# A change to a kernel

A Trainium2 kernel in Tile. Each change is traced through the code before it is run; then its result is given, and at the end why.

## The inputs

From the reference program:

~~~python
D_MODEL = 1024
BATCH = 1
SEQ = 1024
DEPTH = 1
PLE_DIM = 256
CONV_HEADS = 8
CONV_HEAD_DIM = 64
CONV_WIDTH = CONV_HEADS * CONV_HEAD_DIM
CONV_K = 3
MLA_HEADS = 8
Q_LORA = 256
KV_LORA = 128
QK_NOPE = 64
QK_ROPE = 32
V_HEAD = 64
MLA_WIDTH = MLA_HEADS * V_HEAD
D_MIX = CONV_WIDTH + MLA_WIDTH
D_IN = 3 * CONV_WIDTH + Q_LORA + KV_LORA + QK_ROPE
D_FF = 2816
FFN_CONV_K = 3
Q_BLOCK = 128
ROPE_THETA = 10000.0
EPS = 1e-6
kernel_name = "hybrid_shortconv_mla_convffn_ple"
_first_inputs = setup_inputs
_narrow_inputs = setup_inputs
~~~

The reference program's inputs, by name, type and shape:

~~~text
x: float32 [1, 1024, 1024]
p: float32 [1, 1, 1024, 256]
norm_mix_g: float32 [1, 1024]
w_in: float32 [1, 1024, 1952]
conv_w: float32 [1, 3, 512]
q_norm_g: float32 [1, 256]
w_uq: float32 [1, 256, 768]
kv_norm_g: float32 [1, 128]
w_ukv: float32 [1, 128, 1024]
w_o: float32 [1, 1024, 1024]
norm_ffn_g: float32 [1, 1024]
w_up: float32 [1, 1024, 5632]
ffn_conv_w: float32 [1, 3, 5632]
ffn_conv_b: float32 [1, 5632]
w_down: float32 [1, 2816, 1024]
ple_norm_g: float32 [1, 1024]
w_ple_gate: float32 [1, 1024, 1024]
w_ple_proj: float32 [1, 256, 1024]
final_norm_g: float32 [1024]
~~~

## The kernel

This version passes the check below. Parts that the changes do not touch are left out, as marked.

~~~python
from contextlib import ExitStack
import concourse.bass as bass
import concourse.tile as tile
from concourse import mybir
from concourse._compat import with_exitstack
F32 = mybir.dt.float32
FR = mybir.dt.float32r
I32 = mybir.dt.int32
AF = mybir.ActivationFunctionType
ALU = mybir.AluOpType
AX = mybir.AxisListType
P = 128
S = 1024
D = 1024
H = 8
NC_ = D // P
NFF = 22
EPS = 1e-6
SCALE = 96.0 ** -0.5
DGROUPS = [3, 3, 3, 2]
POOLW = 256
ACTN = (0, 3, 6)
V_MIX, V_FFN, V_PLE, V_FIN, V_Q, V_KV, V_CW, V_FW, V_FB = 0, 8, 16, 24, 32, 34, 35, 47, 179
NV = 223
U_CONV, U_OC, U_OM, U_UP, U_GATE, U_PROJ = 0, 12, 16, 20, 64, 72
@with_exitstack
def tile_block(ctx, tc, xT, pT, wlat, wun, wdn, wuq, wukv, vecs, cst, out):
    nc = tc.nc
    mm = nc.tensor.matmul
    act = nc.scalar.activation
    tt = nc.vector.tensor_tensor
    ptt = nc.gpsimd.tensor_tensor
    stt = nc.vector.scalar_tensor_tensor
    ctx.enter_context(tc.manual_schedule(engines={mybir.EngineType.PE}))
    def pool(name, side, bufs=1):
        st = ExitStack()
        p = st.enter_context(tc.tile_pool(name=name, bufs=bufs, side=side, reuse_waits="tile"))
        return p, st.close
    const, const_done = pool("const", "left")
    wp, wp_done = pool("wp", "left", 2)
    tmp, tmp_done = pool("tmp", "left", 4)
    pst = ExitStack()
    ps = pst.enter_context(tc.tile_pool(name="ps", bufs=2, space=bass.MemoryType.PSUM, reuse_waits="tile"))
    ps_done = pst.close
    dram = ctx.enter_context(tc.tile_pool(name="dram", bufs=1, space=bass.MemoryType.DRAM))
    f = lambda t: t.bitcast(F32)
    HALF = [slice(0, 512), slice(512, 1024)]
    tpool = [tmp]
    def ft(dt=F32, shape=None):
        return tpool[0].tile(shape or [P, S], dt, name="tmp")
    def big():
        return ps.tile([P, S], F32, name="big")
    smallf = [lambda: ps.tile([P, 512], F32, name="small", bufs=4)]
    def small():
        return smallf[0]()
    def halves(p):
        return [p[:, s] for s in HALF]
    def pieces(acc):
        if isinstance(acc, list):
            return [(acc[i], HALF[i]) for i in range(2)]
        return [(acc, slice(0, S))]
    clock = [0.0]
    later = []
    def defer(us, fn):
        later.append((clock[0] + us, len(later), fn))
    def tick(us):
        clock[0] += us
        while True:
            due = [x for x in later if x[0] <= clock[0]]
            if not due:
                return
            x = min(due)
            later.remove(x)
            x[2]()
    def flush():
        while later:
            x = min(later)
            later.remove(x)
            x[2]()
    vec = const.tile([P, NV], F32, name="vec")
    nc.scalar.dma_start(out=vec, in_=vecs)
    ident = const.tile([P, P], F32, name="ident")
    ones = const.tile([P, 1], F32, name="ones")
    nc.vector.memset(ones, 1.0)
    eps = const.tile([P, 1], F32, name="eps")
    nc.vector.memset(eps, EPS)
    warm = const.tile([P, 1], F32, name="warm")
    act(out=warm, in_=eps, func=AF.Copy)
    onesr = const.tile([P, P], FR, name="onesr")
    nc.vector.memset(f(onesr), 1.0)
    def vc(i):
        return vec[:, i:i + 1]
    def load_raw(src, n=1024, eng=None):
        raw = wp.tile([P, n], F32, name="wraw", bufs=3)
        (eng or nc.sync).dma_start(out=raw, in_=src)
        return raw
    def load_unit(src, n=1024):
        raw = load_raw(src, n)
        wh = wp.tile([P, n], FR, name="whi")
        wl = wp.tile([P, n], FR, name="wlo")
        act(out=wh, in_=raw, func=AF.Copy)
        ptt(out=wl, in0=raw, in1=f(wh), op=ALU.subtract)
        return wh, wl
    def gemm(acc, wh, wl, xh, xl, first, last, sl=HALF, more=False):
        hv = acc if isinstance(acc, list) else halves(acc)
        for p, s in zip(hv, sl):
            mm(p, wh, xh[:, s], start=first, stop=False, skip_group_check=more)
        for p, s in zip(hv, sl):
            mm(p, wh, xl[:, s], start=False, stop=False, skip_group_check=more)
        for p, s in zip(hv, sl):
            mm(p, wl, xh[:, s], start=False, stop=last, skip_group_check=more)
        tick(0.00127 * sum(x.stop - x.start for x in sl))
    def blocks(acc, w, base, xh, xl, ks, n):
        for k in ks:
            c = slice((base + k) * P, (base + k) * P + P)
            gemm(acc, w[0][:, c], w[1][:, c], xh[k], xl[k], k == 0, k == n - 1)
    def unit_gemm(u, xh, xl, acc=None):
        w = load_unit(wun[u])
        acc = acc or big()
        blocks(acc, w, 0, xh, xl, range(8), 8)
        return acc
    def rsqrt(y, v, t):
        ts = nc.vector.tensor_scalar
        yi = y.bitcast(I32)
        ts(out=yi, in0=v.bitcast(I32), scalar1=1, scalar2=None, op0=ALU.logical_shift_right)
        ts(out=yi, in0=yi, scalar1=-1.0, scalar2=float(0x5F3759DF), op0=ALU.mult, op1=ALU.add)
        for _ in range(3):
            act(out=t, in_=y, func=AF.Square)
            stt(out=t, in0=t, scalar=-0.5, in1=v, op0=ALU.mult, op1=ALU.mult)
            stt(out=y, in0=t, scalar=1.5, in1=y, op0=ALU.add, op1=ALU.mult)
    def rbc(ss, dim, r, wait, then, gap=0.5, sh=None, sl=None):
        n = ss.shape[1]
        sh = sh or ft(FR)[:, 0:n]
        sl = sl or ft(FR)[:, 0:n]
        nc.vector.tensor_copy(out=sh, in_=ss)
        tt(out=sl, in0=ss, in1=f(sh), op=ALU.subtract)
        q = ft()[:, 0:n]
        parts = [slice(c, min(c + 512, n)) for c in range(0, n, 512)]
        def part(i):
            s = parts[i]
            p = small()[:, 0:s.stop - s.start]
            mm(p, onesr, sh[:, s], start=True, stop=False)
            mm(p, onesr, sl[:, s], start=False, stop=True)
            act(out=ss[:, s], in_=p, func=AF.Identity, scale=1.0 / dim, bias=eps)
            rsqrt(r[:, s], ss[:, s], q[:, s])
            if i + 1 < len(parts):
                defer(gap, lambda: part(i + 1))
            else:
                then(r)
        defer(wait, lambda: part(0))
    def rbc_last(sums, dim, then):
        n = sums[0].shape[1] // P
        p8 = small()
        for t in range(n):
            for i, ss in enumerate(sums):
                mm(p8[:, t:t + 1], ss[:, t * P:t * P + P], ones, start=i == 0, stop=i == len(sums) - 1)
        v, y, t = [const.tile([P, n], F32, name=m) for m in ("rv", "ry", "rt")]
        nc.vector.tensor_scalar(out=v, in0=p8[:, 0:n], scalar1=1.0 / dim, scalar2=EPS, op0=ALU.mult, op1=ALU.add)
        act(out=t, in_=v, func=AF.Sqrt)
        nc.vector.reciprocal(out=y, in_=t)
        stt(out=t, in0=y, scalar=-0.5, in1=y, op0=ALU.mult, op1=ALU.mult)
        tt(out=t, in0=t, in1=v, op=ALU.mult)
        stt(out=y, in0=t, scalar=1.5, in1=y, op0=ALU.add, op1=ALU.mult)
        p = small()[:, 0:n * P]
        for t in range(n):
            mm(p[:, t * P:t * P + P], y[:, t:t + 1].to_broadcast([P, P]), ident, start=True, stop=True)
        then(p)
    def conv3(src, w, bias):
        t = ft()
        if bias is None:
            act(out=t, in_=src, func=AF.Copy, scale=vc(w + 1))
        else:
            act(out=t, in_=src, func=AF.Identity, scale=vc(w + 1), bias=vc(bias))
        stt(out=t[:, 1:S], in0=src[:, 0:S - 1], scalar=vc(w), in1=t[:, 1:S], op0=ALU.mult, op1=ALU.add)
        stt(out=t[:, 0:S - 1], in0=src[:, 1:S], scalar=vc(w + 2), in1=t[:, 0:S - 1], op0=ALU.mult, op1=ALU.add)
        return t
    def split(src, hi, lo, eng=None):
        nc.scalar.copy(out=hi, in_=src)
        (eng or nc.gpsimd).tensor_tensor(out=lo, in0=src, in1=f(hi), op=ALU.subtract)
    def split_gain(x, g, hi, lo):
        act(out=hi, in_=x, func=AF.Copy, scale=g)
        stt(out=lo, in0=x, scalar=g, in1=f(hi), op0=ALU.mult, op1=ALU.subtract)
    def square_acc(ss, x, first, eng=None):
        if first:
            act(out=ss, in_=x, func=AF.Square)
        else:
            q = ft()[:, 0:x.shape[1]]
            act(out=q, in_=x, func=AF.Square)
            (eng or nc.gpsimd).tensor_tensor(out=ss, in0=ss, in1=q, op=ALU.add)
    def times(out_, acc, b):
        for p, s in pieces(acc):
            tt(out=out_[:, s], in0=p, in1=b[:, s], op=ALU.mult)
    latp, lat_done = pool("latp", "left")
    hp, h_done = pool("hp", "right")
    rawp, raw_done = pool("rawp", "right")
    qh = [latp.tile([P, S], FR, name=f"qh{i}") for i in range(2)]
    ql = [latp.tile([P, S], FR, name=f"ql{i}") for i in range(2)]
    kvh = latp.tile([P, S], FR, name="kvh")
    kvl = latp.tile([P, S], FR, name="kvl")
    T = latp.tile([P, S], F32, name="ropet")
    kth = [latp.tile([P, S], FR, name=f"kth{i}") for i in range(3)]
    ktl = [latp.tile([P, S], FR, name=f"ktl{i}") for i in range(3)]
    hh = [hp.tile([P, S], FR, name=f"hh{c}") for c in range(NC_)]
    hl = [hp.tile([P, S], FR, name=f"hl{c}") for c in range(NC_)]
    ss = rawp.tile([P, S], F32, name="ss")
# ... lines 206 to 208 left out
    for c in range(NC_):
        raw = load_raw(wlat[c], 448)
# ... lines 211 to 218 left out
        wh = wp.tile([P, 512], FR, name="whi")
        wl = wp.tile([P, 384], FR, name="wlo")
# ... lines 221 to 229 left out
        tt(out=wl, in0=raw[:, 0:384], in1=f(wh)[:, 0:384], op=ALU.subtract)
        tt(out=wh[:, 384:448], in0=raw[:, 384:448], in1=f(wh)[:, 448:512], op=ALU.subtract)
# ... lines 232 to 242 left out
    rawq = [rawp.tile([P, S], F32, name=f"rawq{i}") for i in range(2)]
    rawkv = rawp.tile([P, S], F32, name="rawkv")
    rawkr = rawp.tile([P, S], F32, name="rawkr")
    nc.vector.tensor_copy(out=rawq[0], in_=pq[0])
    nc.scalar.copy(out=rawq[1], in_=pq[1])
# ... lines 248 to 250 left out
        nc.scalar.copy(out=rawkv[:, s], in_=pkv[h])
        nc.scalar.copy(out=krt[64:128, s], in_=pkr[h][0:64])
        tt(out=rawkr[64:128, s], in0=pkr[h][64:128], in1=krt[64:128, s], op=ALU.add)
    def lat_norm(rows, dim, g, his, los):
        for i, t in enumerate(rows):
            square_acc(ss, t, i == 0)
        def then(r):
            for i, t in enumerate(rows):
                stt(out=t, in0=t, scalar=vc(g + i), in1=r, op0=ALU.mult, op1=ALU.mult)
                split(t, his[i], los[i])
        r = rawp.tile([P, S], F32, name="rbc")
        defer(14.0, lambda: rbc(ss, dim, r, 6.0, then, sh=kth[1], sl=kth[2]))
    r1 = [None]
    def lat_q():
        for t in rawq:
            ptt(out=t, in0=t, in1=r1[0], op=ALU.mult)
        lat_norm(rawq, 256, V_Q, qh, ql)
    def lat_kv():
        ptt(out=rawkv, in0=rawkv, in1=r1[0], op=ALU.mult)
        lat_norm([rawkv], 128, V_KV, [kvh], [kvl])
    def k_split(b, r, c, src):
        act(out=kth[b][r, c], in_=src, func=AF.Copy, scale=SCALE)
        stt(out=ktl[b][r, c], in0=src, scalar=SCALE, in1=f(kth[b])[r, c], op0=ALU.mult, op1=ALU.subtract)
    def lat_kr():
        tt(out=rawkr[64:128], in0=rawkr[64:128], in1=r1[0][64:128], op=ALU.mult)
        tt(out=rawkr[64:128], in0=rawkr[64:128], in1=T[64:128], op=ALU.mult)
        sw = ft()
        nc.scalar.copy(out=sw[64:96], in_=rawkr[96:128])
        nc.scalar.copy(out=sw[96:128], in_=rawkr[64:96])
        tt(out=sw[64:128], in0=sw[64:128], in1=rawkr[64:128], op=ALU.add)
        k_split(0, slice(64, 128), slice(0, S), sw[64:128])
        for i in range(1, 3):
            nc.vector.tensor_copy(out=kth[i][64:128], in_=f(kth[0])[64:128])
            nc.vector.tensor_copy(out=ktl[i][64:128], in_=f(ktl[0])[64:128])
    def set_r1(r):
        r1[0] = r
        defer(10, lat_q)
        defer(42, lat_kv)
        defer(80, lat_kr)
    rbc(ss, D, hp.tile([P, S], F32, name="rbc"), 6.0, set_r1)
    ycp, yc_done = pool("ycp", "left")
    yh, yl = [], []
    for b in range(4):
        pc = unit_gemm(U_CONV + 3 * b, hh, hl)
        t0 = ft()
        times(t0, pc, r1[0])
        pg = unit_gemm(U_CONV + 3 * b + 1, hh, hl)
        ptt(out=t0, in0=t0, in1=r1[0], op=ALU.mult)
        tt(out=t0, in0=pg, in1=t0, op=ALU.mult)
        t1 = conv3(t0, V_CW + 3 * b, None)
        ptt(out=t1, in0=t1, in1=r1[0], op=ALU.mult)
        pb = unit_gemm(U_CONV + 3 * b + 2, hh, hl)
        tt(out=t1, in0=pb, in1=t1, op=ALU.mult)
        a = ycp.tile([P, S], FR, name=f"ych{b}")
        z = ycp.tile([P, S], FR, name=f"ycl{b}")
# ... lines 306 to 313 left out
    YH = [yp.tile([P, S], FR, name=f"ymh{i}") for i in range(4)]
    YL = [yp.tile([P, S], FR, name=f"yml{i}") for i in range(4)]
    V = [atp.tile([P, H, P], FR, name=f"v{k}") for k in range(8)]
    kwh = atp.tile([P, 512], FR, name="kwh")
    kwl = atp.tile([P, 512], FR, name="kwl")
    raw = load_raw(wukv)
    vwh = atp.tile([P, 512], FR, name="vwh")
    vwl = atp.tile([P, 512], FR, name="vwl")
    nc.scalar.copy(out=vwh, in_=raw[:, 512:1024])
    ptt(out=vwl, in0=raw[:, 512:1024], in1=f(vwh), op=ALU.subtract)
    nc.scalar.copy(out=kwh, in_=raw[:, 0:512])
    ptt(out=kwl, in0=raw[:, 0:512], in1=f(kwh), op=ALU.subtract)
    def v_chunk(k):
        c = slice(k * P, k * P + P)
        p = small()
        mm(p, kvh[:, c], vwh, start=True, stop=False)
        mm(p, kvh[:, c], vwl, start=False, stop=False)
        mm(p, kvl[:, c], vwh, start=False, stop=True)
        p3 = p.rearrange("p (h v) -> p h v", v=64)
        nc.scalar.copy(out=V[k][:, :, 0:64], in_=p3)
        tt(out=V[k][:, :, 64:128], in0=p3, in1=f(V[k])[:, :, 0:64], op=ALU.subtract)
        tick(0.65)
    def k_pair(h, n):
        p = small()
        c = slice(h * 64, h * 64 + P)
        gemm([p], kwh[:, c], kwl[:, c], kvh, kvl, True, True, [HALF[n]])
        for i in range(2):
            k_split((h + i) % 3, slice(0, 64), HALF[n], p[i * 64:i * 64 + 64])
    uq = [None]
    def q_head(h, n):
        if h % 2 == 0 and n == 0:
            uq[0] = load_unit(wuq[h // 2], 512)
        if n == 0:
            qT[h] = [atp.tile([P, S], FR, name=m, bufs=2) for m in ("qth", "qtl")]
        p = small()
        s = HALF[n]
        wh, wl = uq[0]
# ... lines 351 to 354 left out
        tt(out=q, in0=p, in1=T[:, s], op=ALU.mult)
        split(q, qT[h][0][:, s], qT[h][1][:, s])
    qT = {}
    x1d = dram.tile([NC_, P, S], F32, name="x1d")
    oc = {}
    ow = {}
    def out_conv(d, ks):
        if d % 2 == 0 and ks[0] == 0:
            ow[d // 2] = load_unit(wun[U_OC + d // 2])
        if d not in oc:
            oc[d] = [small(), small()] if d == 7 else big()
        blocks(oc[d], ow[d // 2], d % 2 * 4, yh, yl, ks, 4)
        if ks[-1] == 3:
            x = ft()
            nc.sync.dma_start(out=x, in_=xT[d])
            for p, s in pieces(oc[d]):
                tt(out=x[:, s], in0=p, in1=x[:, s], op=ALU.add)
            nc.sync.dma_start(out=x1d[d], in_=x)
    NT = 8 * H
    E_ = {}
    PT = {}
    def scores(i):
# ... lines 377 to 387 left out
        m = const.tile([P, 1], F32, name="mx", bufs=4)
        su = const.tile([P, 1], F32, name="sm", bufs=4)
# ... lines 390 to 392 left out
        nc.vector.reciprocal(out=su, in_=su)
# ... lines 394 to 402 left out
    def transposes(i):
        if i % 2 == 0:
            PT[i // 2] = (ptp.tile([P, 8, 256], FR, name="pth"), ptp.tile([P, 8, 256], FR, name="ptl"))
        pth, ptl = PT[i // 2]
# ... lines 407 to 416 left out
    def values(j):
        h = j // 4
        pth, ptl = PT.pop(j)
# ... lines 420 to 427 left out
        y = yp.tile([P, 256], F32, name="yt", bufs=3)
        nc.scalar.copy(out=y[b], in_=o[64:128])
        tt(out=y[b], in0=o[0:64], in1=y[b], op=ALU.add)
        nc.gpsimd.tensor_copy(out=YH[h // 2][b, c], in_=y[b])
        ptt(out=YL[h // 2][b, c], in0=y[b], in1=f(YH[h // 2])[b, c], op=ALU.subtract)
# ... lines 433 to 464 left out
    lat_done()
    xt, xt_done = pool("xt", "left", 9)
    sp, s_done = pool("sp", "left")
    plp, pl_done = pool("plp", "left")
    x1 = [xt.tile([P, S], F32, name="xt") for c in range(NC_)]
    for d in range(NC_):
        nc.sync.dma_start(out=x1[d], in_=x1d[d])
    x2d = dram.tile([NC_, P, S], F32, name="x2d")
    accs = {}
    ws = {}
    def out_mla(d, ks):
        if d % 2 == 0 and ks[0] == 0:
            ws[d // 2] = load_unit(wun[U_OM + d // 2])
        if d not in accs:
            accs[d] = [small(), small()] if d == 2 else big()
        blocks(accs[d], ws[d // 2], d % 2 * 4, YH, YL, ks, 4)
# ... lines 481 to 484 left out
    ss = ft()
    ph = []
    for d in range(NC_):
        out_mla(d, [3] if d < 3 else [0, 1, 2, 3])
        for p, s in pieces(accs[d]):
            tt(out=x1[d][:, s], in0=p, in1=x1[d][:, s], op=ALU.add)
        square_acc(ss, x1[d], d == 0)
        nc.sync.dma_start(out=x2d[d], in_=x1[d])
        if d in (3, 4):
            raw = load_raw(pT[d - 3])
            ph.append((plp.tile([P, S], FR, name=f"pth{d}"), plp.tile([P, S], FR, name=f"ptl{d}")))
            split(raw, *ph[-1])
    y_done()
    ps_done()
    pb = ctx.enter_context(tc.tile_pool(name="pb", bufs=8, space=bass.MemoryType.PSUM, reuse_waits="tile"))
    def bank():
        return pb.tile([P, 512], F32, name="bk")
    smallf[0] = bank
    T1S, T2S = HALF
    def moving(y1, y2, one, two):
        b = {}
        def put(name, src, mk, n):
            h, z = mk(), mk()
            nc.scalar.copy(out=h, in_=src)
            tt(out=z, in0=src, in1=f(h), op=ALU.subtract)
            if n == 1:
                b[name[0]] = (h, z)
            else:
                for m, s in zip(name, HALF):
                    b[m] = (h[:, s], z[:, s])
        put(["b11"], y1[:, T1S], one, 1)
        put(["b21", "b22"], y2, two, 2)
        sub = ALU.subtract
        tt(out=y1[:, T1S], in0=y1[:, T2S], in1=y1[:, T1S], op=sub)
        tt(out=y1[:, T2S], in0=y2[:, T2S], in1=y1[:, T2S], op=sub)
        put(["t1", "t3"], y1, two, 2)
        tt(out=y2[:, T2S], in0=y2[:, T2S], in1=y1[:, T1S], op=sub)
        tt(out=y2[:, T1S], in0=y2[:, T1S], in1=y2[:, T2S], op=sub)
        put(["t4", "t2"], y2, two, 2)
        return b
    def stationary(g, u, n, mid, mk):
        lo, hi = slice(0, n), slice(n, 2 * n)
        a = {}
        def put(names, src, h, z, eng):
            nc.scalar.copy(out=h, in_=src)
            eng.tensor_tensor(out=z, in0=src, in1=f(h), op=ALU.subtract)
            for i, m in enumerate(names):
                c = slice(i * n, i * n + n)
                a[m] = (h[:, c], z[:, c])
        w2 = lambda m: wp.tile([P, 2 * n], FR, name=m)
        put(["a11", "a12"], g, w2("whi"), w2("wlo"), nc.vector)
        s14, s23 = mk("s14"), mk("s23")
        tt(out=s14[:, lo], in0=u[:, lo], in1=u[:, hi], op=ALU.add)
        tt(out=s23[:, lo], in0=s14[:, lo], in1=g[:, lo], op=ALU.subtract)
        tt(out=s14[:, hi], in0=g[:, hi], in1=s23[:, lo], op=ALU.subtract)
        put(["s1", "s4"], s14, mid(2), mid(2), nc.vector)
        tt(out=s23[:, hi], in0=g[:, lo], in1=u[:, lo], op=ALU.subtract)
        put(["s2", "s3"], s23, mid(2), mid(2), nc.vector)
        put(["a22"], u[:, hi], mid(1), mid(1), nc.gpsimd)
        return a
    FULL = [slice(0, 512)]
    TERMS = {1: ("a11", "b11"), 2: ("a12", "b21"), 3: ("s4", "b22"), 4: ("a22", "t4"),
             5: ("s1", "t1"), 6: ("s2", "t2"), 7: ("s3", "t3")}
    BANK = {1: 0, 2: 0, 6: 1, 7: 1, 4: 1, 5: 2, 3: 2}
    FIRST = (1, 6, 5)
    class Unit:
        def __init__(self, a, bs, read):
            self.a, self.bs, self.read, self.banks = a, bs, read, {}
        def step(self, i):
            m = BANK[i]
            if i in FIRST:
                self.banks[m] = bank()
            p = self.banks[m]
            wh, wl = self.a[TERMS[i][0]]
            n = len(self.bs)
            for k, b in enumerate(self.bs):
                c = slice(k * P, k * P + P)
                xh, xl = b[TERMS[i][1]]
                gemm([p], wh[:, c], wl[:, c], xh, xl, i in FIRST and k == 0, k == n - 1, FULL, i not in FIRST)
            self.read(i, p)
    held = [None]
    def run(unit):
        for i in (1, 6, 5, 2, 7, 3):
            unit.step(i)
            if i == 1 and held[0]:
                held[0].step(4)
        held[0] = unit
    def run_last():
        held[0].step(4)
        held[0] = None
    bxp, bx_done = pool("bx", "right")
    pjd = dram.tile([NC_, P, S], F32, name="pjd")
    gud = dram.tile([NFF, P, S], F32, name="gud")
    hf = []
    b1 = lambda: bxp.tile([P, 512], FR, name="b1", bufs=24)
    b2 = lambda: bxp.tile([P, S], FR, name="b2", bufs=8)
    bt = lambda: xt.tile([P, S], FR, name="xt")
    def up_moving(r):
        sub = ALU.subtract
        bs = [{} for _ in range(4)]
        def put(src, h, z):
            nc.scalar.copy(out=h, in_=src)
            tt(out=z, in0=src, in1=f(h), op=sub)
            return h, z
        def norm(c):
            stt(out=x1[c], in0=x1[c], scalar=vc(V_FFN + c), in1=r, op0=ALU.mult, op1=ALU.mult)
        for k in range(4):
            norm(k)
            bs[k]["b11"] = put(x1[k][:, T1S], b1(), b1())
        for k in range(4):
            tt(out=x1[k][:, T1S], in0=x1[k][:, T2S], in1=x1[k][:, T1S], op=sub)
            bs[k]["t1"] = put(x1[k][:, T1S], b1(), b1())
        for k in range(4):
            norm(k + 4)
            h, z = put(x1[k + 4], b2(), b2())
            for m, s in zip(("b21", "b22"), HALF):
                bs[k][m] = (h[:, s], z[:, s])
        for k in range(4):
            tt(out=x1[k][:, T2S], in0=x1[k + 4][:, T2S], in1=x1[k][:, T2S], op=sub)
            bs[k]["t3"] = put(x1[k][:, T2S], b1(), b1())
        for k in range(4):
            y1, y2 = x1[k], x1[k + 4]
            tt(out=y2[:, T2S], in0=y2[:, T2S], in1=y1[:, T1S], op=sub)
            tt(out=y2[:, T1S], in0=y2[:, T1S], in1=y2[:, T2S], op=sub)
        for k in range(4):
            h, z = put(x1[k + 4], bt(), bt())
            for m, s in zip(("t4", "t2"), HALF):
                bs[k][m] = (h[:, s], z[:, s])
        hf.extend(bs)
    rbc(ss, D, plp.tile([P, S], F32, name="rbc"), 9.0, up_moving)
    for d in range(NC_):
        if d % 4 == 0:
            wj = load_unit(wun[U_PROJ + d // 4])
        acc = [bank(), bank()]
        for k in range(2):
            c = slice((d % 4 * 2 + k) * P, (d % 4 * 2 + k) * P + P)
            gemm(acc, wj[0][:, c], wj[1][:, c], ph[k][0], ph[k][1], k == 0, k == 1)
        t = ft()
        for p, s in pieces(acc):
            nc.scalar.copy(out=t[:, s], in_=p)
        nc.sync.dma_start(out=pjd[d], in_=t)
    pl_done()
    tmpb, tmpb_done = pool("tmpb", "left", 4)
    def up_unit(c):
        raws = [load_raw(wun[U_UP + 2 * c + j]) for j in range(2)]
        mid = lambda n: sp.tile([P, n * 512], FR, name=f"wm{n}", bufs=6 if n == 2 else 4)
        a = stationary(raws[0], raws[1], 512, mid, lambda m: sp.tile([P, S], F32, name=m))
        ag, au = tmp.tile([P, S], F32, name="tmp"), tmp.tile([P, S], F32, name="tmp")
        add = lambda o, p, q: tt(out=o, in0=p, in1=q, op=ALU.add)
        out_, half = [], []
        def read(i, p):
            g1, g2, u1, u2 = ag[:, T1S], ag[:, T2S], au[:, T1S], au[:, T2S]
            if i == 1:
                nc.scalar.copy(out=u1, in_=p)
            elif i == 5:
                add(u2, p, u1)
            elif i == 2:
                nc.scalar.copy(out=g1, in_=p)
            elif i == 7:
                add(u2, p, u2)
            elif i in (3, 6):
                add(g2, p, g2 if half else u1)
                half.append(i)
            else:
                add(u1, p, u1)
                tpool[0] = tmpb
                t = conv3(au, V_FW + 6 * c + 3, V_FB + 2 * c + 1)
                tt(out=t, in0=out_[0], in1=t, op=ALU.mult)
                nc.sync.dma_start(out=gud[c], in_=t)
            if i in (3, 6) and len(half) == 2:
                tpool[0] = tmpb
                t = conv3(ag, V_FW + 6 * c, V_FB + 2 * c)
                act(out=t, in_=t, func=AF.Silu)
                out_.append(t)
        return Unit(a, hf, read)
# ... lines 660 to 663 left out
    for c in range(2, NFF):
        run(up_unit(c))
    run_last()
    tmpb_done()
    s_done()
    xt_done()
    bx_done()
    tpool[0] = tmp
    xp, x_done = pool("xp", "left")
    x1 = [xp.tile([P, S], F32, name=f"x{c}") for c in range(NC_)]
    for d in range(NC_):
        nc.sync.dma_start(out=x1[d], in_=x2d[d])
    g1s = [xp.tile([P, 512], F32, name=f"g{j}") for j in range(4)]
    sp, s_done = pool("sq", "left")
    bxp, bx_done = pool("by", "right")
    e1 = lambda: bxp.tile([P, 512], FR, name="e1", bufs=8)
    e2 = lambda: bxp.tile([P, S], FR, name="e2", bufs=21)
    def group_moving(pairs):
        bs = []
        for q in pairs:
            y = [tmp.tile([P, S], F32, name="tmp") for _ in range(2)]
            for j in range(2):
                nc.sync.dma_start(out=y[j], in_=gud[2 * q + j])
            bs.append(moving(y[0], y[1], e1, e2))
        return bs
    def down_unit(col, pairs, bs, j, gi):
        n = len(pairs) * P
        raws = []
        for i in range(2):
            raws.append(load_raw(wdn[:, col + 2 * n * i:col + 2 * n * i + 2 * n], 2 * n))
        mid = lambda m: sp.tile([P, m * n], FR, name=f"wm{m}", bufs=6 if m == 2 else 4)
        a = stationary(raws[0], raws[1], n, mid, lambda m: sp.tile([P, 2 * n], F32, name=m))
        xa, xb = x1[2 * j], x1[2 * j + 1]
        def add(o, p):
            tt(out=o, in0=p, in1=o, op=ALU.add)
        def read(i, p):
            if i == 1:
                if gi == 0:
                    nc.scalar.copy(out=g1s[j], in_=p)
                else:
                    add(g1s[j], p)
            else:
                add({2: xa[:, T1S], 6: xa[:, T2S], 5: xb[:, T2S], 7: xb[:, T2S], 3: xa[:, T2S], 4: xb[:, T1S]}[i], p)
            if gi == len(DGROUPS) - 1:
                if i == 1:
                    for o in (xa[:, T2S], xb[:, T1S], xb[:, T2S]):
                        tt(out=o, in0=o, in1=g1s[j], op=ALU.add)
                if i == 4:
                    for d in (2 * j, 2 * j + 1):
                        hh.append(e2())
                        hl.append(e2())
                        split_gain(x1[d], vc(V_PLE + d), hh[d], hl[d])
                        square_acc(ss, x1[d], d == 0)
        return Unit(a, bs, read)
    hh, hl = [], []
    ss = xp.tile([P, S], F32, name="ss")
    col = 0
    q0 = 0
    for gi, n in enumerate(DGROUPS):
        bs = group_moving(range(q0, q0 + n))
        for j in range(4):
            run(down_unit(col, range(q0, q0 + n), bs, j, gi))
            col += 4 * n * P
        q0 += n
    run_last()
    s_done()
    tl, tl_done = pool("tl", "left")
    tmpb, tmpb_done = pool("tmpb", "left", 3)
    r3 = [None]
    gate_pend = []
    last_sq = []
    PARTS = [(0, 512), (512, 768), (768, 1024)]
    sf = [tl.tile([P, b - a], F32, name=f"sf{i}") for i, (a, b) in enumerate(PARTS)]
    pjs = {}
    def gate_evac(i, d, pg, pj):
        a, b = PARTS[i]
        s = slice(a, b)
        g = ft()[:, 0:b - a]
        tt(out=g, in0=pg, in1=r3[0][:, s], op=ALU.mult)
        act(out=g, in_=g, func=AF.Sigmoid)
        if b == S and d == NC_ - 1:
            act(out=warm, in_=g[:, 0:1], func=AF.Sqrt)
        z = ft()[:, 0:b - a]
        tt(out=z, in0=pj, in1=g, op=ALU.mult)
        tt(out=x1[d][:, s], in0=x1[d][:, s], in1=z, op=ALU.add)
        if b == S and d == NC_ - 1:
            tt(out=z, in0=x1[d][:, s], in1=x1[d][:, s], op=ALU.mult)
            last_sq.append(z)
        else:
            square_acc(sf[i], x1[d][:, s], d == 0, nc.vector)
        if b == S and d in (0, 1, 4):
            act(out=x1[d][:, s], in_=x1[d][:, s], func=AF.Copy, scale=vc(V_FIN + d))
    def set_r3(r):
        r3[0] = r
        while gate_pend:
            gate_evac(*gate_pend.pop(0))
    def final(i):
        a, b = PARTS[i]
        def put(d, o, r):
            stt(out=o, in0=x1[d][:, a:b], scalar=vc(V_FIN + d), in1=r, op0=ALU.mult, op1=ALU.mult)
        def put_late(d, r):
            o = x1[d][:, a:b]
            put(d, o, r)
            nc.sync.dma_start(out=out[d][:, a:b], in_=o)
        def run(r):
            if b < S:
                for d in range(NC_):
                    defer(9.0 + 2.0 * d, lambda d=d: put_late(d, r))
                return
            tpool[0] = tmpb
            rs = ft()[:, 0:b - a]
            nc.scalar.copy(out=rs, in_=r)
            for i, (d0, d1) in enumerate(((2, 3), (0, 5), (1, 6), (4, 7))):
                tpool[0] = tmp if i < 3 else tmpb
                o = ft(F32, [P, 2, b - a])
                for j, d in enumerate((d0, d1)):
                    if d in (0, 1, 4):
                        ptt(out=o[:, j], in0=x1[d][:, a:b], in1=rs, op=ALU.mult)
                    else:
                        put(d, o[:, j], r)
                eng = nc.scalar if i % 2 else nc.sync
                eng.dma_start(out=out[d0:d1 + 1:d1 - d0, :, a:b].rearrange("d p t -> p d t"), in_=o)
        return run
    rbc(ss, D, tl.tile([P, S], F32, name="rbc"), 8.0, set_r3)
    for i, (a, b) in enumerate(PARTS):
        s = slice(a, b)
        for d in range(NC_):
            w = load_unit(wun[U_GATE + d])
            pj = tl.tile([P, 512], F32, name="pj", bufs=4)[:, 0:b - a]
            nc.sync.dma_start(out=pj, in_=pjd[d][:, s])
            pg = bank()[:, 0:b - a]
            for k in range(NC_):
                c = slice(k * P, k * P + P)
                gemm([pg], w[0][:, c], w[1][:, c], hh[k], hl[k], k == 0, k == NC_ - 1, [s])
            if r3[0] is None:
                gate_pend.append((i, d, pg, pj))
            else:
                gate_evac(i, d, pg, pj)
        if b < S:
            rbc(sf[i], D, tl.tile([P, b - a], F32, name="rf"), 5.0, final(i))
        else:
            rbc_last([sf[i]] + last_sq, D, final(i))
    flush()
    tmpb_done()
    tl_done()
    bx_done()
# ... lines 810 to 815 left out
    dim = 32
# ... lines 817 to 828 left out
def kernel(**inputs):
# ... lines 830 to 834 left out
    def chunks(w):
        return w.reshape(-1, P, w.shape[1])
    def unit(w):
        return np.ascontiguousarray(chunks(w).transpose(1, 0, 2)).reshape(P, -1)
    def units_dk(w, per):
        k, n = w.shape[0] // P, w.shape[1] // P
        t = w.reshape(k, P, n // per, per, P).transpose(2, 1, 3, 0, 4)
        return [t[i].reshape(P, -1) for i in range(n // per)]
    w_in, w_o, w_up, w_dn = a["w_in"][0], a["w_o"][0], a["w_up"][0], a["w_down"][0]
# ... lines 844 to 849 left out
    for c in range(NFF):
        for o in (0, NFF * P):
            us.append(unit(w_up[:, o + c * P:o + c * P + P]))
    dn = []
    q0 = 0
    for n in DGROUPS:
        w = w_dn[2 * q0 * P:2 * (q0 + n) * P].reshape(n, 2, P, 4, 2, P)
        for j in range(4):
            dn.append(np.ascontiguousarray(w[:, :, :, j].transpose(2, 3, 1, 0, 4)).reshape(P, -1))
        q0 += n
    for d in range(NC_):
        us.append(unit(a["w_ple_gate"][0][:, d * P:d * P + P]))
    us += units_dk(a["w_ple_proj"][0], 4)
    def swap(w):
        return cat([w[..., 16:32], w[..., 0:16]], -1)
# ... lines 865 to 869 left out
    ukv = a["w_ukv"][0].reshape(P, H, 2, 64).transpose(0, 2, 1, 3).reshape(P, 1024)
    def col(v):
        return v.reshape(-1, P).T
    def convw(w):
        n = w.shape[1] // P
        return w.reshape(3, n, P).transpose(2, 1, 0)
# ... lines 876 to 893 left out
    for k, v in arrs.items():
# ... lines 895 to 897 left out
        args.append(nc.dram_tensor(f"in_{k}_dram", v.shape, F32, kind="ExternalInput").ap())
    args.append(nc.dram_tensor("out_0_dram", (NC_, P, S), F32, kind="ExternalOutput").ap())
# ... lines 900 to 905 left out
~~~

## The check

Each version is built for the chip and then run in the instruction-level simulator with its race detector on. The run must end, and the outputs must be finite and agree with the reference within bounds. A version can fail by a data race, a semaphore race, a deadlock, NaN or inf, wrong values, a read of memory that it has not written, or a refusal by the build. The simulator fills memory that was never written with NaN and refuses most reads of bytes that still belong to an earlier tile. Tile gives a tile its slot at its first write; tiles of one tag take their slots in the order in which the code first writes them, while other ready work may be reordered; a deadlock over slots is found when the kernel is built. The race detector takes semaphore waits and drains, with what follows from them, as order. Queue order serves between TensorE's matmuls and transposes, except in the row-tile case below; on another engine it does not order a compute instruction's write after an earlier compute instruction's read, whatever the distance. It also counts as data races, when nothing orders them, two engines on one PSUM bank and 32-partition quadrant, reads included; two matmuls from different row tiles of one tiling mode into one bank and quadrant; and two Pool instructions in which different Q7 cores both read or both write the same 16 partitions, the cores being counted from each operand's start partition. A wait on an engine's compute instruction covers its earlier compute instructions. Most reads of SBUF or PSUM bytes last written under another tensor's name are refused, padding included.

## Change 1, to the kernel above

~~~diff
--- before.py
+++ after.py
@@ -17,7 +17,7 @@
 NFF = 22
 EPS = 1e-6
 SCALE = 96.0 ** -0.5
-DGROUPS = [3, 3, 3, 2]
+GROUPS = [4, 3, 3, 3, 3, 3, 3]
 POOLW = 256
 ACTN = (0, 3, 6)
 V_MIX, V_FFN, V_PLE, V_FIN, V_Q, V_KV, V_CW, V_FW, V_FB = 0, 8, 16, 24, 32, 34, 35, 47, 179
@@ -86,20 +86,18 @@
     nc.vector.memset(eps, EPS)
     warm = const.tile([P, 1], F32, name="warm")
     act(out=warm, in_=eps, func=AF.Copy)
-    onesr = const.tile([P, P], FR, name="onesr")
-    nc.vector.memset(f(onesr), 1.0)
     def vc(i):
         return vec[:, i:i + 1]
     def load_raw(src, n=1024, eng=None):
         raw = wp.tile([P, n], F32, name="wraw", bufs=3)
         (eng or nc.sync).dma_start(out=raw, in_=src)
         return raw
-    def load_unit(src, n=1024):
+    loeng = [nc.gpsimd]
+    def load_unit(src, n=1024, to=None):
         raw = load_raw(src, n)
-        wh = wp.tile([P, n], FR, name="whi")
-        wl = wp.tile([P, n], FR, name="wlo")
+        wh, wl = to or (wp.tile([P, n], FR, name="whi"), wp.tile([P, n], FR, name="wlo"))
         act(out=wh, in_=raw, func=AF.Copy)
-        ptt(out=wl, in0=raw, in1=f(wh), op=ALU.subtract)
+        loeng[0].tensor_tensor(out=wl, in0=raw, in1=f(wh), op=ALU.subtract)
         return wh, wl
     def gemm(acc, wh, wl, xh, xl, first, last, sl=HALF, more=False):
         hv = acc if isinstance(acc, list) else halves(acc)
@@ -119,52 +117,42 @@
         acc = acc or big()
         blocks(acc, w, 0, xh, xl, range(8), 8)
         return acc
-    def rsqrt(y, v, t):
-        ts = nc.vector.tensor_scalar
-        yi = y.bitcast(I32)
-        ts(out=yi, in0=v.bitcast(I32), scalar1=1, scalar2=None, op0=ALU.logical_shift_right)
-        ts(out=yi, in0=yi, scalar1=-1.0, scalar2=float(0x5F3759DF), op0=ALU.mult, op1=ALU.add)
-        for _ in range(3):
-            act(out=t, in_=y, func=AF.Square)
-            stt(out=t, in0=t, scalar=-0.5, in1=v, op0=ALU.mult, op1=ALU.mult)
-            stt(out=y, in0=t, scalar=1.5, in1=y, op0=ALU.add, op1=ALU.mult)
-    def rbc(ss, dim, r, wait, then, gap=0.5, sh=None, sl=None):
-        n = ss.shape[1]
-        sh = sh or ft(FR)[:, 0:n]
-        sl = sl or ft(FR)[:, 0:n]
-        nc.vector.tensor_copy(out=sh, in_=ss)
-        tt(out=sl, in0=ss, in1=f(sh), op=ALU.subtract)
-        q = ft()[:, 0:n]
-        parts = [slice(c, min(c + 512, n)) for c in range(0, n, 512)]
-        def part(i):
-            s = parts[i]
-            p = small()[:, 0:s.stop - s.start]
-            mm(p, onesr, sh[:, s], start=True, stop=False)
-            mm(p, onesr, sl[:, s], start=False, stop=True)
-            act(out=ss[:, s], in_=p, func=AF.Identity, scale=1.0 / dim, bias=eps)
-            rsqrt(r[:, s], ss[:, s], q[:, s])
-            if i + 1 < len(parts):
-                defer(gap, lambda: part(i + 1))
-            else:
-                then(r)
-        defer(wait, lambda: part(0))
-    def rbc_last(sums, dim, then):
+    def norm(sums, dim, wait, then, gap=3.0):
         n = sums[0].shape[1] // P
-        p8 = small()
-        for t in range(n):
-            for i, ss in enumerate(sums):
-                mm(p8[:, t:t + 1], ss[:, t * P:t * P + P], ones, start=i == 0, stop=i == len(sums) - 1)
-        v, y, t = [const.tile([P, n], F32, name=m) for m in ("rv", "ry", "rt")]
-        nc.vector.tensor_scalar(out=v, in0=p8[:, 0:n], scalar1=1.0 / dim, scalar2=EPS, op0=ALU.mult, op1=ALU.add)
-        act(out=t, in_=v, func=AF.Sqrt)
-        nc.vector.reciprocal(out=y, in_=t)
-        stt(out=t, in0=y, scalar=-0.5, in1=y, op0=ALU.mult, op1=ALU.mult)
-        tt(out=t, in0=t, in1=v, op=ALU.mult)
-        stt(out=y, in0=t, scalar=1.5, in1=y, op0=ALU.add, op1=ALU.mult)
-        p = small()[:, 0:n * P]
-        for t in range(n):
-            mm(p[:, t * P:t * P + P], y[:, t:t + 1].to_broadcast([P, P]), ident, start=True, stop=True)
-        then(p)
+        ts, vt = nc.vector.tensor_scalar, nc.vector.tensor_tensor
+        def first():
+            p8 = small()
+            for t in range(n):
+                for i, ss in enumerate(sums):
+                    mm(p8[:, t:t + 1], ss[:, t * P:t * P + P], ones, start=i == 0, stop=i == len(sums) - 1)
+            v, y, t = [const.tile([P, 8], F32, name=m, bufs=2)[:, 0:n] for m in ("rv", "ry", "rt")]
+            ts(out=v, in0=p8[:, 0:n], scalar1=1.0 / dim, scalar2=EPS, op0=ALU.mult, op1=ALU.add)
+            yi = y.bitcast(I32)
+            ts(out=yi, in0=v.bitcast(I32), scalar1=1, scalar2=None, op0=ALU.logical_shift_right)
+            ts(out=yi, in0=yi, scalar1=-1.0, scalar2=float(0x5F3759DF), op0=ALU.mult, op1=ALU.add)
+            for _ in range(3):
+                vt(out=t, in0=y, in1=y, op=ALU.mult)
+                stt(out=t, in0=t, scalar=-0.5, in1=v, op0=ALU.mult, op1=ALU.mult)
+                stt(out=y, in0=t, scalar=1.5, in1=y, op0=ALU.add, op1=ALU.mult)
+            defer(gap, lambda: second(y))
+        def second(y):
+            rs = []
+            for t in range(n):
+                if t % 4 == 0:
+                    rs.append(small()[:, 0:min(4, n - t) * P])
+                c = t % 4 * P
+                mm(rs[-1][:, c:c + P], y[:, t:t + 1].to_broadcast([P, P]), ident, start=True, stop=True)
+            then(rs)
+        if wait is None:
+            first()
+        else:
+            defer(wait, first)
+    def spread(r, then):
+        def put(rs):
+            for p, s in zip(rs, HALF):
+                nc.scalar.copy(out=r[:, s], in_=p)
+            then(r)
+        return put
     def conv3(src, w, bias):
         t = ft()
         if bias is None:
@@ -259,7 +247,7 @@
                 stt(out=t, in0=t, scalar=vc(g + i), in1=r, op0=ALU.mult, op1=ALU.mult)
                 split(t, his[i], los[i])
         r = rawp.tile([P, S], F32, name="rbc")
-        defer(14.0, lambda: rbc(ss, dim, r, 6.0, then, sh=kth[1], sl=kth[2]))
+        defer(14.0, lambda: norm([ss], dim, 6.0, spread(r, then)))
     r1 = [None]
     def lat_q():
         for t in rawq:
@@ -287,7 +275,7 @@
         defer(10, lat_q)
         defer(42, lat_kv)
         defer(80, lat_kr)
-    rbc(ss, D, hp.tile([P, S], F32, name="rbc"), 6.0, set_r1)
+    norm([ss], D, 6.0, spread(hp.tile([P, S], F32, name="rbc"), set_r1))
     ycp, yc_done = pool("ycp", "left")
     yh, yl = [], []
     for b in range(4):
@@ -465,7 +453,7 @@
     lat_done()
     xt, xt_done = pool("xt", "left", 9)
     sp, s_done = pool("sp", "left")
-    plp, pl_done = pool("plp", "left")
+    tmpb, tmpb_done = pool("tmpb", "left", 4)
     x1 = [xt.tile([P, S], F32, name="xt") for c in range(NC_)]
     for d in range(NC_):
         nc.sync.dma_start(out=x1[d], in_=x1d[d])
@@ -488,11 +476,15 @@
         out_mla(d, [3] if d < 3 else [0, 1, 2, 3])
         for p, s in pieces(accs[d]):
             tt(out=x1[d][:, s], in0=p, in1=x1[d][:, s], op=ALU.add)
-        square_acc(ss, x1[d], d == 0)
+        if d < 7:
+            square_acc(ss, x1[d], d == 0)
+        else:
+            sq = ft()
+            act(out=sq, in_=x1[d], func=AF.Square)
         nc.sync.dma_start(out=x2d[d], in_=x1[d])
         if d in (3, 4):
             raw = load_raw(pT[d - 3])
-            ph.append((plp.tile([P, S], FR, name=f"pth{d}"), plp.tile([P, S], FR, name=f"ptl{d}")))
+            ph.append((tmpb.tile([P, S], FR, name="tmp"), tmpb.tile([P, S], FR, name="tmp")))
             split(raw, *ph[-1])
     y_done()
     ps_done()
@@ -501,27 +493,6 @@
         return pb.tile([P, 512], F32, name="bk")
     smallf[0] = bank
     T1S, T2S = HALF
-    def moving(y1, y2, one, two):
-        b = {}
-        def put(name, src, mk, n):
-            h, z = mk(), mk()
-            nc.scalar.copy(out=h, in_=src)
-            tt(out=z, in0=src, in1=f(h), op=ALU.subtract)
-            if n == 1:
-                b[name[0]] = (h, z)
-            else:
-                for m, s in zip(name, HALF):
-                    b[m] = (h[:, s], z[:, s])
-        put(["b11"], y1[:, T1S], one, 1)
-        put(["b21", "b22"], y2, two, 2)
-        sub = ALU.subtract
-        tt(out=y1[:, T1S], in0=y1[:, T2S], in1=y1[:, T1S], op=sub)
-        tt(out=y1[:, T2S], in0=y2[:, T2S], in1=y1[:, T2S], op=sub)
-        put(["t1", "t3"], y1, two, 2)
-        tt(out=y2[:, T2S], in0=y2[:, T2S], in1=y1[:, T1S], op=sub)
-        tt(out=y2[:, T1S], in0=y2[:, T1S], in1=y2[:, T2S], op=sub)
-        put(["t4", "t2"], y2, two, 2)
-        return b
     def stationary(g, u, n, mid, mk):
         lo, hi = slice(0, n), slice(n, 2 * n)
         a = {}
@@ -579,30 +550,32 @@
     b1 = lambda: bxp.tile([P, 512], FR, name="b1", bufs=24)
     b2 = lambda: bxp.tile([P, S], FR, name="b2", bufs=8)
     bt = lambda: xt.tile([P, S], FR, name="xt")
-    def up_moving(r):
+    def up_moving(rs):
         sub = ALU.subtract
         bs = [{} for _ in range(4)]
         def put(src, h, z):
             nc.scalar.copy(out=h, in_=src)
             tt(out=z, in0=src, in1=f(h), op=sub)
             return h, z
-        def norm(c):
-            stt(out=x1[c], in0=x1[c], scalar=vc(V_FFN + c), in1=r, op0=ALU.mult, op1=ALU.mult)
+        def scaled(c, i):
+            o = x1[c][:, HALF[i]]
+            stt(out=o, in0=o, scalar=vc(V_FFN + c), in1=rs[i], op0=ALU.mult, op1=ALU.mult)
         for k in range(4):
-            norm(k)
+            scaled(k, 0)
             bs[k]["b11"] = put(x1[k][:, T1S], b1(), b1())
         for k in range(4):
+            scaled(k, 1)
             tt(out=x1[k][:, T1S], in0=x1[k][:, T2S], in1=x1[k][:, T1S], op=sub)
             bs[k]["t1"] = put(x1[k][:, T1S], b1(), b1())
         for k in range(4):
-            norm(k + 4)
+            scaled(k + 4, 0)
+            scaled(k + 4, 1)
             h, z = put(x1[k + 4], b2(), b2())
             for m, s in zip(("b21", "b22"), HALF):
                 bs[k][m] = (h[:, s], z[:, s])
         for k in range(4):
             tt(out=x1[k][:, T2S], in0=x1[k + 4][:, T2S], in1=x1[k][:, T2S], op=sub)
             bs[k]["t3"] = put(x1[k][:, T2S], b1(), b1())
-        for k in range(4):
             y1, y2 = x1[k], x1[k + 4]
             tt(out=y2[:, T2S], in0=y2[:, T2S], in1=y1[:, T1S], op=sub)
             tt(out=y2[:, T1S], in0=y2[:, T1S], in1=y2[:, T2S], op=sub)
@@ -611,20 +584,22 @@
             for m, s in zip(("t4", "t2"), HALF):
                 bs[k][m] = (h[:, s], z[:, s])
         hf.extend(bs)
-    rbc(ss, D, plp.tile([P, S], F32, name="rbc"), 9.0, up_moving)
-    for d in range(NC_):
+    wj = []
+    def embed(d):
         if d % 4 == 0:
-            wj = load_unit(wun[U_PROJ + d // 4])
+            wj.append(load_unit(wun[U_PROJ + d // 4]))
         acc = [bank(), bank()]
+        w = wj[-1]
         for k in range(2):
             c = slice((d % 4 * 2 + k) * P, (d % 4 * 2 + k) * P + P)
-            gemm(acc, wj[0][:, c], wj[1][:, c], ph[k][0], ph[k][1], k == 0, k == 1)
+            gemm(acc, w[0][:, c], w[1][:, c], ph[k][0], ph[k][1], k == 0, k == 1)
         t = ft()
         for p, s in pieces(acc):
             nc.scalar.copy(out=t[:, s], in_=p)
         nc.sync.dma_start(out=pjd[d], in_=t)
-    pl_done()
-    tmpb, tmpb_done = pool("tmpb", "left", 4)
+    norm([ss, sq], D, 5.0, up_moving)
+    for d in range(5):
+        embed(d)
     def up_unit(c):
         raws = [load_raw(wun[U_UP + 2 * c + j]) for j in range(2)]
         mid = lambda n: sp.tile([P, n * 512], FR, name=f"wm{n}", bufs=6 if n == 2 else 4)
@@ -661,6 +636,8 @@
     for i in (1, 5, 2, 3, 6, 7, 4):
         for unit in pair:
             unit.step(i)
+        for d in {1: [5], 5: [6, 7]}.get(i, []):
+            embed(d)
     for c in range(2, NFF):
         run(up_unit(c))
     run_last()
@@ -669,66 +646,56 @@
     xt_done()
     bx_done()
     tpool[0] = tmp
+    loeng[0] = nc.vector
     xp, x_done = pool("xp", "left")
     x1 = [xp.tile([P, S], F32, name=f"x{c}") for c in range(NC_)]
-    for d in range(NC_):
-        nc.sync.dma_start(out=x1[d], in_=x2d[d])
-    g1s = [xp.tile([P, 512], F32, name=f"g{j}") for j in range(4)]
-    sp, s_done = pool("sq", "left")
-    bxp, bx_done = pool("by", "right")
-    e1 = lambda: bxp.tile([P, 512], FR, name="e1", bufs=8)
-    e2 = lambda: bxp.tile([P, S], FR, name="e2", bufs=21)
-    def group_moving(pairs):
-        bs = []
-        for q in pairs:
-            y = [tmp.tile([P, S], F32, name="tmp") for _ in range(2)]
-            for j in range(2):
-                nc.sync.dma_start(out=y[j], in_=gud[2 * q + j])
-            bs.append(moving(y[0], y[1], e1, e2))
-        return bs
-    def down_unit(col, pairs, bs, j, gi):
-        n = len(pairs) * P
-        raws = []
-        for i in range(2):
-            raws.append(load_raw(wdn[:, col + 2 * n * i:col + 2 * n * i + 2 * n], 2 * n))
-        mid = lambda m: sp.tile([P, m * n], FR, name=f"wm{m}", bufs=6 if m == 2 else 4)
-        a = stationary(raws[0], raws[1], n, mid, lambda m: sp.tile([P, 2 * n], F32, name=m))
-        xa, xb = x1[2 * j], x1[2 * j + 1]
-        def add(o, p):
-            tt(out=o, in0=p, in1=o, op=ALU.add)
-        def read(i, p):
-            if i == 1:
-                if gi == 0:
-                    nc.scalar.copy(out=g1s[j], in_=p)
+    gp, g_done = pool("gp", "right", 12)
+    gt = lambda: gp.tile([P, S], FR, name="gu")
+    hh, hl, wg = [], [], []
+    def gate_unit():
+        d = len(wg)
+        wg.append(load_unit(wun[U_GATE + d], to=(gt(), gt()) if d < 6 else None))
+    col = 0
+    c0 = 0
+    for g, n in enumerate(GROUPS):
+        last = g == len(GROUPS) - 1
+        gu = []
+        for k in range(n):
+            y = ft()
+            nc.sync.dma_start(out=y, in_=gud[c0 + k])
+            gu.append((gt(), gt()))
+            split(y, *gu[-1], nc.vector)
+        if g == 0:
+            for d in range(NC_):
+                nc.sync.dma_start(out=x1[d], in_=x2d[d])
+        gh, gl = [x[0] for x in gu], [x[1] for x in gu]
+        for d in range(NC_):
+            if d % 2 == 0:
+                w = load_unit(wdn[:, col:col + 2 * n * P], 2 * n * P)
+                col += 2 * n * P
+            if d == 0:
+                p01 = [[bank(), bank()] for _ in range(2)]
+                for i in range(2):
+                    blocks(p01[i], w, i * n, gh, gl, range(2), n)
+            p = p01[d] if d < 2 else [bank(), bank()]
+            blocks(p, w, d % 2 * n, gh, gl, range(2 if d < 2 else 0, n), n)
+            for q, s in pieces(p):
+                tt(out=x1[d][:, s], in0=q, in1=x1[d][:, s], op=ALU.add)
+            if last:
+                if d == 0:
+                    ss = xp.tile([P, S], F32, name="ss")
+                    sq = xp.tile([P, S], F32, name="sq")
+                hh.append(xp.tile([P, S], FR, name=f"hh{d}"))
+                hl.append(xp.tile([P, S], FR, name=f"hl{d}"))
+                split_gain(x1[d], vc(V_PLE + d), hh[d], hl[d])
+                if d < 7:
+                    square_acc(ss, x1[d], d == 0, nc.vector)
                 else:
-                    add(g1s[j], p)
-            else:
-                add({2: xa[:, T1S], 6: xa[:, T2S], 5: xb[:, T2S], 7: xb[:, T2S], 3: xa[:, T2S], 4: xb[:, T1S]}[i], p)
-            if gi == len(DGROUPS) - 1:
-                if i == 1:
-                    for o in (xa[:, T2S], xb[:, T1S], xb[:, T2S]):
-                        tt(out=o, in0=o, in1=g1s[j], op=ALU.add)
-                if i == 4:
-                    for d in (2 * j, 2 * j + 1):
-                        hh.append(e2())
-                        hl.append(e2())
-                        split_gain(x1[d], vc(V_PLE + d), hh[d], hl[d])
-                        square_acc(ss, x1[d], d == 0)
-        return Unit(a, bs, read)
-    hh, hl = [], []
-    ss = xp.tile([P, S], F32, name="ss")
-    col = 0
-    q0 = 0
-    for gi, n in enumerate(DGROUPS):
-        bs = group_moving(range(q0, q0 + n))
-        for j in range(4):
-            run(down_unit(col, range(q0, q0 + n), bs, j, gi))
-            col += 4 * n * P
-        q0 += n
-    run_last()
-    s_done()
+                    act(out=sq, in_=x1[d], func=AF.Square)
+                if d in (1, 3, 5):
+                    gate_unit()
+        c0 += n
     tl, tl_done = pool("tl", "left")
-    tmpb, tmpb_done = pool("tmpb", "left", 3)
     r3 = [None]
     gate_pend = []
     last_sq = []
@@ -738,19 +705,20 @@
     def gate_evac(i, d, pg, pj):
         a, b = PARTS[i]
         s = slice(a, b)
-        g = ft()[:, 0:b - a]
+        gz = ft()
+        g, z = gz[:, 0:b - a], gz[:, 512:512 + b - a]
         tt(out=g, in0=pg, in1=r3[0][:, s], op=ALU.mult)
         act(out=g, in_=g, func=AF.Sigmoid)
-        if b == S and d == NC_ - 1:
-            act(out=warm, in_=g[:, 0:1], func=AF.Sqrt)
-        z = ft()[:, 0:b - a]
         tt(out=z, in0=pj, in1=g, op=ALU.mult)
         tt(out=x1[d][:, s], in0=x1[d][:, s], in1=z, op=ALU.add)
         if b == S and d == NC_ - 1:
             tt(out=z, in0=x1[d][:, s], in1=x1[d][:, s], op=ALU.mult)
             last_sq.append(z)
+        elif d == 0:
+            act(out=sf[i], in_=x1[d][:, s], func=AF.Square)
         else:
-            square_acc(sf[i], x1[d][:, s], d == 0, nc.vector)
+            act(out=g, in_=x1[d][:, s], func=AF.Square)
+            tt(out=sf[i], in0=sf[i], in1=g, op=ALU.add)
         if b == S and d in (0, 1, 4):
             act(out=x1[d][:, s], in_=x1[d][:, s], func=AF.Copy, scale=vc(V_FIN + d))
     def set_r3(r):
@@ -765,16 +733,15 @@
             o = x1[d][:, a:b]
             put(d, o, r)
             nc.sync.dma_start(out=out[d][:, a:b], in_=o)
-        def run(r):
+        def run(rs):
+            r = rs[0]
             if b < S:
                 for d in range(NC_):
                     defer(9.0 + 2.0 * d, lambda d=d: put_late(d, r))
                 return
-            tpool[0] = tmpb
-            rs = ft()[:, 0:b - a]
+            rs = tl.tile([P, b - a], F32, name="rf")
             nc.scalar.copy(out=rs, in_=r)
             for i, (d0, d1) in enumerate(((2, 3), (0, 5), (1, 6), (4, 7))):
-                tpool[0] = tmp if i < 3 else tmpb
                 o = ft(F32, [P, 2, b - a])
                 for j, d in enumerate((d0, d1)):
                     if d in (0, 1, 4):
@@ -784,11 +751,13 @@
                 eng = nc.scalar if i % 2 else nc.sync
                 eng.dma_start(out=out[d0:d1 + 1:d1 - d0, :, a:b].rearrange("d p t -> p d t"), in_=o)
         return run
-    rbc(ss, D, tl.tile([P, S], F32, name="rbc"), 8.0, set_r3)
+    norm([ss, sq], D, 6.0, spread(xp.tile([P, S], F32, name="rbc"), set_r3))
     for i, (a, b) in enumerate(PARTS):
         s = slice(a, b)
         for d in range(NC_):
-            w = load_unit(wun[U_GATE + d])
+            if d == len(wg):
+                gate_unit()
+            w = wg[d]
             pj = tl.tile([P, 512], F32, name="pj", bufs=4)[:, 0:b - a]
             nc.sync.dma_start(out=pj, in_=pjd[d][:, s])
             pg = bank()[:, 0:b - a]
@@ -800,13 +769,12 @@
             else:
                 gate_evac(i, d, pg, pj)
         if b < S:
-            rbc(sf[i], D, tl.tile([P, b - a], F32, name="rf"), 5.0, final(i))
+            norm([sf[i]], D, 4.0, final(i))
         else:
-            rbc_last([sf[i]] + last_sq, D, final(i))
+            norm([sf[i]] + last_sq, D, None, final(i), gap=0.0)
     flush()
-    tmpb_done()
     tl_done()
-    bx_done()
+    g_done()
     x_done()
     tmp_done()
     wp_done()
@@ -851,12 +819,10 @@
         for o in (0, NFF * P):
             us.append(unit(w_up[:, o + c * P:o + c * P + P]))
     dn = []
-    q0 = 0
-    for n in DGROUPS:
-        w = w_dn[2 * q0 * P:2 * (q0 + n) * P].reshape(n, 2, P, 4, 2, P)
-        for j in range(4):
-            dn.append(np.ascontiguousarray(w[:, :, :, j].transpose(2, 3, 1, 0, 4)).reshape(P, -1))
-        q0 += n
+    c0 = 0
+    for n in GROUPS:
+        dn += units_dk(w_dn[c0 * P:(c0 + n) * P], 2)
+        c0 += n
     for d in range(NC_):
         us.append(unit(a["w_ple_gate"][0][:, d * P:d * P + P]))
     us += units_dk(a["w_ple_proj"][0], 4)
~~~

### Trace

1. Hunks in order.
- `DGROUPS` becomes `GROUPS = [4, 3, 3, 3, 3, 3, 3]`.
- `onesr` goes. `load_unit` gains `to` and `loeng`.
- `rsqrt`, `rbc` and `rbc_last` become `norm` plus `spread`: one `small()` for sums, up to two for `rs`, and const tags rv/ry/rt with `bufs=2`.
- Latent norms and the first norm go through `spread`.
- `plp` becomes an early `tmpb` (4 slots), which holds the `ph` tiles. The eighth square goes to `sq`.
- `moving` goes. `up_moving` reads two PSUM banks and merges two loops.
- The PLE projection becomes `embed(d)`: 0 to 4 before the units, 5 to 7 between steps of `pair`.
- The down projection becomes a plain gemm with pool `gp` (12 slots, tag gu). Gate weights are kept in `wg`.
- `gate_evac`, `final`, the tail and the host layout of `wdn` change.

2. `norm` arithmetic. For 1024 columns n = 8. Matmul t puts the sum over partitions of `ss[:, t*P:t*P+P]` into column t of `p8`. With two sums the pair of matmuls for a column finishes before the next column's `start` clears the bank's bits, so no open group is hurt; the Trainium skill's PSUM page says a start clears bits and not data. `second` multiplies a broadcast `y` column with `ident`, giving y[n] on every row. `rs` has banks for t = 0..3 and 4..7, matching `HALF`. The operands are SBUF in and PSUM out. The lines that fill `ident` are left out, so whether it is filled before the first norm cannot be seen.

3. Is `r1[0]` set before `times(t0, pc, r1[0])`? One full gemm ticks 1.30. `first` is due at 6.0 and runs at gemm 5 (6.50). `second` is due at 9.50 and runs at gemm 8 (10.40), inside the first `unit_gemm`. It is set in time. Latent norm q: set at about 10, `lat_q` 20, `norm` 34, `first` 40, `second` 43; kv starts its squares near 52, after q's matmuls have read `ss`. The kv result is near 75, and the twelve conv units give about 125. The order holds.

4. `up_moving` timing. `norm([ss, sq], D, 5.0, up_moving)`: `first` at the fourth gemm (5.20, embed(1)), `second` due 8.20, run at the seventh (9.10, embed(3)). `hf` is filled before the units step. Values: `scaled(k, 1)` precedes the T2S read, and in the merged loop each k touches only x1[k] and x1[k+4]. Tags: b1 takes 8+8+8 = 24 and b2 takes 8. bt: the spare slot and x1[0..3] give 5, and x1[4..6] free up as their splits finish. This closes.

5. `ph` tiles in `tmpb`: four tiles, four slots, read until embed(7). `conv3` first draws from `tmpb` when both 3 and 6 have been read, i.e. at step 6 of the order (1, 5, 2, 3, 6, 7, 4). embed(7) is issued after step 5. Those slots free in time. In `tmp`, `au` of both units is written at step 1 and `ag` at step 2, with embed results rotating through the other two slots. No cycle there.

6. PSUM banks around the pair: steps 1 take two banks, embed(5) two, steps 5 two, embed(6) and embed(7) two each after evacuation, steps 6 two. Evacuations are by ACT or DVE and depend on earlier matmuls. Eight slots serve.

7. Weight slots around the pair. `wp` is opened with 2 buffers. `load_unit` writes `whi` and `wlo` there, and `stationary` does too: `w2 = lambda m: wp.tile([P, 2 * n], FR, name=m)`, holding "a11" and "a12". Order of first writes of `whi`:
- wj[0] at embed(0), last read in embed(3);
- wj[1] at embed(4), since `d % 4 == 0`;
- unit 0's `whi`;
- unit 1's `whi`.
The construction of `pair` is left out, but `for c in range(2, NFF)` leaves exactly units 0 and 1 to it.
Slots: wj[0] A, wj[1] B, unit 0 takes A after embed(3). Unit 1 needs A or B.

8. When does either free? embed(5), (6) and (7) use `w = wj[-1]`, that is wj[1], so B frees after embed(7)'s last matmul. A frees after unit 0's last use of a11/a12, which is step 2 (`2: ("a12", "b21")`). TensorE is under `manual_schedule`, so its order is the code's: unit 0 step 1, unit 1 step 1, embed(5), the two steps 5, embed(6), embed(7), the two steps 2.
Unit 1 step 1 reads `self.a["a11"]`, unit 1's `whi`. That write waits for A or B. A waits for unit 0 step 2 and B for embed(7), and both stand behind unit 1 step 1 on the TensorE queue. The cycle is closed. `wlo` has the same count.

9. Could the old code have had this? There all eight projections preceded the pair, so both `wj` tiles had died before unit 1's `whi`. Could another order avoid it? Tiles of one tag are first written in code order, and swapping unit 0 and unit 1 leaves three live tiles in two slots. embed(5) itself cannot move ahead of the steps.

10. Down phase, briefly. Group 0 takes 8 `gu` tiles, and each later group takes 6 as old ones die. Group 6's 6 tiles plus gate units 0..2 (6 tiles) make 12; units 3..5 reuse group 6's slots. Units 6 and 7 keep the two `whi` slots with nobody after them. The host columns `(d % 2 * n + k) * P` match `units_dk(..., 2)`: per block of two d, d then k. The total is 4·22·256 = 22528, as before. `p01` uses separate banks, with start at k = 0 and stop at n-1. No fault.

11. Space. Up phase: wp 28, tmp 16, xt 36, sp 40, tmpb 16, bx 80 KiB, the same sum as before, with const smaller: 512 bytes of `onesr` gone against under 200 added. Down phase: 28+16+108+48+13 = 213 KiB plus const, below that passing peak of 216.

12. Tail. `final` reads `r` from PSUM with `x1` from SBUF, a single PSUM input. At most two such banks are held beside gate banks. `gz` splits into 0:512 and 512:1024 without overlap. This closes.

13. Weighing. The one fault is the slot cycle on `whi`/`wlo`: wj[1], unit 0 and unit 1 are alive together in two slots, while TensorE's fixed order puts both releases behind the consumer. It holds on every schedule and should be met when the kernel is built, before any value is computed. The unseen `ident` fill is a much smaller doubt. The forecast is a deadlock over slots.

Verdict before the run: it deadlocks (chance of passing: 4 in 100).

### Result

The version deadlocked.

~~~text
DeadlockException: Deadlock detected!
Tile wm2_5162 (needed by I-5164, InstTensorCopy from kernel.py::500) is waiting for a slot of tag 'wm2' (without tag= or offset=, a tile's tag is its name) of pool 'sp' (bufs=6); all of that tag's slots are held by wm2_5129, wm2_5130, wm2_5134, wm2_5135, wm2_5157, wm2_5158.
Tile whi_5148 (needed by I-5150, InstTensorCopy from kernel.py::500) is waiting for a slot of tag 'whi' (without tag= or offset=, a tile's tag is its name) of pool 'wp' (bufs=2); all of that tag's slots are held by whi_5094, whi_5120.
Tile wraw_5550 (needed by I-5551, InstDMACopy from kernel.py::93) is waiting for a slot of tag 'wraw' (without tag= or offset=, a tile's tag is its name) of pool 'wp' (bufs=3); all of that tag's slots are held by wraw_5144, wraw_5436, wraw_5438.
Tile wm1_5458 (needed by I-5460, InstTensorCopy from kernel.py::500) is waiting for a slot of tag 'wm1' (without tag= or offset=, a tile's tag is its name) of pool 'sp' (bufs=4); all of that tag's slots are held by wm1_5138, wm1_5139, wm1_5166, wm1_5167.
Tile s23_5445 (needed by I-5453, InstTensorTensor from kernel.py::512) is waiting for a slot of tag 's23' (without tag= or offset=, a tile's tag is its name) of pool 'sp' (bufs=1); all of that tag's slots are held by s23_5153.
If the tiles on a line above must be live at the same time, raise bufs= for their tag or give some of them another tag.
  line 866, in kernel: with tile.TileContext(nc, schedule_with_timeline_sim=True) as tc:
~~~

## Trying a fix

Steps 7 and 8 found it: `whi_5148` is unit 1's tile, while `whi_5094` (wj[1]) and `whi_5120` (unit 0) hold tag `whi` (bufs=2). The other waiting lines queue behind it. The second projection weights need storage outside `wp`, without growing SBUF.

~~~diff
--- before.py
+++ after.py
@@ -588,5 +588,5 @@
     def embed(d):
         if d % 4 == 0:
-            wj.append(load_unit(wun[U_PROJ + d // 4]))
+            wj.append(load_unit(wun[U_PROJ + d // 4], to=(ft(FR), ft(FR)) if d else None))
         acc = [bank(), bank()]
         w = wj[-1]
@@ -594,5 +594,5 @@
             c = slice((d % 4 * 2 + k) * P, (d % 4 * 2 + k) * P + P)
             gemm(acc, w[0][:, c], w[1][:, c], ph[k][0], ph[k][1], k == 0, k == 1)
-        t = ft()
+        t = ft() if d < 5 else xt.tile([P, S], F32, name="xt")
         for p, s in pieces(acc):
             nc.scalar.copy(out=t[:, s], in_=p)
~~~

`whi` and `wlo` then carry wj[0], unit 0 and unit 1, and wj[0] dies at embed(3). In `tmp`, wj[1] and both `au` fill four slots, and `ag` waits only for embed(7), ahead of step 2. Results of embed(5) to embed(7) rotate through the ninth `xt` slot beside eight `bt` tiles. No pool grows. Remaining risks are the left-out lines and a later fault that the deadlock hid. Chance of passing: 82 in 100.

The patched version passed the check.

The run confirms that the patch as a whole builds and keeps the outputs within bounds; the patched version was not run on a chip. It cures the fault for the check, and embed(5) to embed(7) stay between the steps. It gives up slack: their results share one `xt` slot, and `tmp` stays full until wj[1] dies. Neither hunk was run alone. Naming the message's tiles for `pair` rests on left-out lines.

## Why change 1 failed

The deciding rule is that a slot's release must not stand behind the matmul that waits for that slot. It follows from Tile's slot rule together with TensorE's `manual_schedule`, which keeps the code's order; the message and the passing run bear it out. Before the change the same `load_unit` and `stationary` lines were safe, because all eight projections came before `pair` and both `wj` tiles had seen their last matmul there.

On a chip. The build stops while the instructions are being ordered, so no program exists and nothing reaches a chip.

The trace in hindsight. The forecast was right, and steps 7 and 8 decided it; both hold. Step 7 inferred the two units of `pair` from `for c in range(2, NFF)`, since the construction is left out; the message fits that reading. The deadlock says nothing of the `ident` doubt in step 2, but the patched version passed with `ident` used in the same `norm`. The closures of steps 3, 4, 6, 10, 11 and 12 fit that pass too. Step 11 names too small a peak: in the version before the change, `plp` with its four `ph` tiles and `rbc` (20 KiB) was open beside `bx`, which makes 220 KiB plus const, not 216. Its conclusion stands. The patch changed the `tmp` rotation of step 5, so for that part the pass bears on the new arrangement only.

To carry over. When a matmul block is moved between steps of other units under a manual TensorE order, list for each shared weight tag every tile live at the new place, and check that some slot's last reader stands before the first matmul that needs the next tile.
